# A change to a kernel

A Trainium2 kernel in raw Bass. Each change is traced through the code before it is run; then its result is given, and at the end why.

## The inputs

From the reference program:

~~~python
D_MODEL = 1024
BATCH = 1
SEQ = 1024
DEPTH = 2
Q_BLOCK = 128
NEG_INF = -1e30
MLA_HEADS = 8
MLA_Q_LORA = 256
MLA_KV_LORA = 128
MLA_NOPE_DIM = 64
MLA_ROPE_DIM = 32
MLA_V_DIM = 64
MLA_QK_DIM = MLA_NOPE_DIM + MLA_ROPE_DIM
ROPE_THETA = 10000.0
CONV_CHANNELS = 512
CONV_WIDTH = 31
MIX0_IN = MLA_Q_LORA + MLA_KV_LORA + MLA_ROPE_DIM + 2 * CONV_CHANNELS
MIX0_OUT = MLA_HEADS * MLA_V_DIM + CONV_CHANNELS
NSA_HEADS = 16
NSA_KV_GROUPS = 2
NSA_HEADS_PER_GROUP = NSA_HEADS // NSA_KV_GROUPS
NSA_HEAD_DIM = 64
NSA_KV_WIDTH = NSA_KV_GROUPS * NSA_HEAD_DIM
NSA_IN = NSA_HEADS * NSA_HEAD_DIM + 6 * NSA_KV_WIDTH + 3 * NSA_HEADS
CMP_BLOCK = 32
CMP_STRIDE = 16
CMP_HIDDEN = 128
SLC_BLOCK = 64
SLC_TOP_N = 8
WINDOW = 256
FORCE_SCORE = 1e4
MOE_GROUPS = 4
MOE_EXPERTS_PER_GROUP = 8
MOE_EXPERTS = MOE_GROUPS * MOE_EXPERTS_PER_GROUP
MOE_TOP_K = 2
MOE_HIDDEN = 256
MOE_ROW_BLOCK = 128
kernel_name = "hybrid_mla_conformer_nsa_hmoe"
~~~

The reference program's inputs, by name, type and shape:

~~~text
x: float32 [1, 1024, 1024]
positions: int32 [1, 1024]
norm_mix: float32 [2, 1024]
norm_ffn: float32 [2, 1024]
mix0_w_in: float32 [1, 1024, 1440]
mla_q_a_norm: float32 [1, 256]
mla_w_uq: float32 [1, 256, 768]
mla_kv_a_norm: float32 [1, 128]
mla_w_ukv: float32 [1, 128, 1024]
mla_q_norm: float32 [1, 96]
mla_k_norm: float32 [1, 96]
conv_dw_w: float32 [1, 31, 512]
conv_dw_b: float32 [1, 512]
conv_ln_g: float32 [1, 512]
conv_ln_b: float32 [1, 512]
mix0_w_out: float32 [1, 1024, 1024]
nsa_w_in: float32 [1, 1024, 1840]
nsa_q_norm: float32 [1, 64]
nsa_k_norm_cmp: float32 [1, 64]
nsa_k_norm_slc: float32 [1, 64]
nsa_k_norm_win: float32 [1, 64]
nsa_cmp_pe_k: float32 [1, 32, 64]
nsa_cmp_w1_k: float32 [1, 2048, 128]
nsa_cmp_w2_k: float32 [1, 128, 64]
nsa_cmp_pe_v: float32 [1, 32, 64]
nsa_cmp_w1_v: float32 [1, 2048, 128]
nsa_cmp_w2_v: float32 [1, 128, 64]
nsa_w_out: float32 [1, 1024, 1024]
moe_router_group: float32 [2, 1024, 4]
moe_router_group_b: float32 [2, 4]
moe_router_expert: float32 [2, 1024, 32]
moe_router_expert_b: float32 [2, 32]
moe_w_gate: float32 [2, 32, 1024, 256]
moe_w_up: float32 [2, 32, 1024, 256]
moe_w_down: float32 [2, 32, 256, 1024]
~~~

## The kernel

This version passes the check below. Parts that the changes do not touch are left out, as marked.

~~~python
from contextlib import ExitStack
import numpy as np
import concourse.bass as bass
from concourse import mybir
F32 = mybir.dt.float32
I32 = mybir.dt.int32
U32 = mybir.dt.uint32
ALU = mybir.AluOpType
ACT = mybir.ActivationFunctionType
X_AXIS = mybir.AxisListType.X
# ... lines 11 to 16 stand in the diff
RMS_EPS = 1e-6
LN_EPS = 1e-5
BIG = 1e30
MLA_HEADS = 8
Q_LORA = 256
KV_LORA = 128
NOPE = 64
ROPE = 32
HALF = ROPE // 2
V_DIM = 64
QK = NOPE + ROPE
LATENT = Q_LORA + KV_LORA + ROPE
CONV = 512
CONV_TILES = CONV // P
# ... lines 31 to 33 left out
class Phase:
# ... lines 35 to 44 left out
    def ps(self, name, shape=(P, BANK)):
        return self.stack.enter_context(self.nc.psum_tensor(f"{self.name}_{name}", list(shape), F32))
# ... lines 47 to 50 left out
def clear_semaphores(nc):
    numbers = sorted(set(Phase.numbers))
    ends = [n for n in numbers if n + 1 not in numbers]
    for first, last in zip([n for n in numbers if n - 1 not in numbers], ends):
        nc.gpsimd.sem_clear(range(first, last + 1))
# ... lines 56 to 59 left out
        self.eng, self.sem, self.n = eng, sem, 0
# ... lines 61 to 64 left out
def over(ap, shape):
    return ap.broadcast_to(list(shape))
# ... lines 67 to 83 left out
def norm_columns(nc, name, x_rows, gain_row, ident, h_cols, h_dram=None):
    with Phase(nc, name) as ph:
        gain = ph.sb("gain", [P, D])
        square = ph.sb("square", [P, 2, D])
        total = ph.sb("total", [P, TILES])
        mean = ph.sb("mean", [P, TILES])
        inv = ph.sb("inv", [P, TILES])
        rstd = ph.sb("rstd", [P, TILES])
        h_rows = ph.sb("h_rows", [P, 3, D])
        turn = [ph.ps(f"turn{i}") for i in range(8)]
# ... lines 94 to 97 left out
        GROUPS = 2
        def bank(t, g):
            return turn[(t * GROUPS + g) % 8]
        with nc.Block() as block:
# ... lines 102 to 111 left out
            def _(act):
                for t in range(TILES):
                    if t >= 2:
                        act.wait_ge(summed, t - 1)
                    act.activation(square[:, t % 2, :], x_rows[:, t, :], ACT.Square,
                                   accum_out=total[:, t:t + 1]).then_inc(summed, 1)
                act.wait_ge(own, 2)
                act.activation(rstd[:, :], inv[:, :], ACT.Sqrt).then_inc(rstd_ready, 1)
# ... lines 120 to 128 left out
            def _(dve):
                mine = Own(dve, own)
                dve.wait_ge(summed, TILES)
                mine.link(dve.tensor_scalar(mean[:, :], total[:, :], 1.0 / D, RMS_EPS, ALU.mult, ALU.add))
                mine.link(dve.reciprocal(inv[:, :], mean[:, :]))
# ... lines 134 to 166 left out
def mix0_input(nc, h_cols, w_in, w_in_here, latents, conv_out, A):
# ... lines 168 to 170 left out
    with Phase(nc, "mix0in") as ph:
# ... lines 172 to 175 left out
        bias = ph.sb("bias", [P, CONV_TILES])
# ... lines 177 to 182 left out
        with nc.Block() as block:
            @block.sync
            def _(sp):
                with nc.allow_non_contiguous_dma(reason="small weights, once"):
# ... lines 187 to 189 left out
                    sp.dma_start(bias[:, :], A["conv_dw_b"][0].rearrange("(c p) -> p c", p=P)).then_inc(small_here, 16)
# ... lines 191 to 221 left out
            def _(dve):
# ... lines 223 to 233 left out
                for ct in range(CONV_TILES):
                    dve.wait_ge(glu_ready, HALVES * (ct + 1))
                    for j in range(TAPS):
                        to = odd[:, :] if j % 2 else conv_out[:, ct, :]
# ... lines 238 to 255 left out
def conv_norm(nc, conv_out, ones, o_cols, A):
    HALVES = SEQ // BANK
    with Phase(nc, "convnorm") as ph:
# ... lines 259 to 262 left out
        inv = ph.sb("inv", [P, SEQ])
# ... lines 264 to 271 left out
        with nc.Block() as block:
# ... lines 273 to 312 left out
            def _(act):
# ... lines 314 to 316 left out
                for h in range(HALVES):
                    act.wait_ge(own, 2 * (h + 1))
                    act.activation(rstd[:, part(h)], inv[:, part(h)], ACT.Sqrt).then_inc(rstd_ready, 1)
                act.wait_ge(here, 32)
                act.wait_ge(sum_ready, 2 * HALVES)
                for n, (h, ct) in enumerate(units):
                    act.wait_ge(scaled, n + 1)
                    act.activation(centred[:, ct, part(h)], centred[:, ct, part(h)], ACT.Identity,
                                   bias=b[:, ct:ct + 1], scale=g[:, ct:ct + 1]).then_inc(affine, 1)
                    act.wait_ge(affine, n + 1)
                    act.activation(square[:, ct, part(h)], centred[:, ct, part(h)], ACT.Sigmoid).then_inc(sig_ready, 1)
def project_out(nc, name, o_cols, w_view, x_rows):
    HALVES = D // BANK
    with Phase(nc, name) as ph:
# ... lines 331 to 333 left out
        done, added = ph.sem("done"), ph.sem("added")
        with nc.Block() as block:
# ... lines 336 to 340 left out
            def _(pe):
                for n in range(HALVES * TILES):
# ... lines 343 to 345 left out
                    if n >= 8:
                        pe.wait_ge(added, n - 7)
# ... lines 348 to 352 left out
            def _(dve):
                for n in range(HALVES * TILES):
# ... lines 355 to 357 left out
                    dve.tensor_tensor(part, acc[n % 8][:, :], part, ALU.add).then_inc(added, 1)
def mla_inputs(nc, latents, q_cols, k_cols, v_rows, ident, A):
    HEADS2 = 2 * MLA_HEADS
    UP = MLA_HEADS * QK
    with Phase(nc, "mlain") as ph:
# ... lines 363 to 370 left out
        turns = ph.sb("turns", [P, TILES, HALF])
# ... lines 372 to 386 left out
        turn = [ph.ps(f"turn{i}") for i in range(3)]
# ... lines 388 to 392 left out
        GROUPS = HEADS2 // 4
        with nc.Block() as block:
# ... lines 395 to 416 left out
            def _(pe):
# ... lines 418 to 435 left out
                def columns(t):
                    pe.wait_ge(qk_ready, t + 1)
                    for g in range(GROUPS):
# ... lines 439 to 441 left out
                        for j in range(4):
                            last = pe.transpose(turn[n % 3][0:QK, j * P:(j + 1) * P], qk[:, t % 2, 4 * g + j, :], ident[:, :])
# ... lines 444 to 449 left out
            def head_columns(n):
                t, g = n // GROUPS, n % GROUPS
                to = q_cols if g < GROUPS // 2 else k_cols
                h = 4 * (g % (GROUPS // 2))
                return to[0:QK, h:h + 4, t * P:(t + 1) * P]
            @block.scalar
            def _(act):
                for t in range(TILES):
                    for part, (lo, hi) in enumerate(((0, Q_LORA), (Q_LORA, Q_LORA + KV_LORA))):
# ... lines 459 to 461 left out
                        act.activation(junk[:, part, 0:hi - lo], latents[:, t, lo:hi], ACT.Square,
# ... lines 463 to 465 left out
                def up(t):
# ... lines 467 to 476 left out
                    kv = kv_up[:, :].rearrange("p (h d) -> p h d", d=NOPE + V_DIM)
                    act.activation(qk[:, t % 2, MLA_HEADS:, 0:NOPE], kv[:, :, 0:NOPE], ACT.Copy).then_inc(qk_copied, 1)
                    act.activation(v_rows[:, t, :].rearrange("p (h d) -> p h d", d=V_DIM), kv[:, :, NOPE:],
# ... lines 480 to 485 left out
                def columns(t):
                    act.wait_ge(own, 3 + 2 * (t + 1))
                    act.activation(rstd[:, t % 2, :], ssum[:, t % 2, :], ACT.Sqrt).then_inc(rstd_ready, 1)
                    for g in range(0, GROUPS, 2):
                        n = GROUPS * t + g
                        act.wait_ge(turned, n + 1)
                        act.activation(head_columns(n), turn[n % 3][0:QK, :].rearrange("p (h n) -> p h n", h=4),
# ... lines 493 to 503 left out
            def _(dve):
# ... lines 505 to 510 left out
                mine.link(dve.reciprocal(lat_sum[:, :, :], lat_sum[:, :, :]))
                dve.wait_ge(here, HERE)
                def up(t):
# ... lines 514 to 516 left out
                    for part, (lo, hi) in enumerate(((0, Q_LORA), (Q_LORA, Q_LORA + KV_LORA))):
                        dve.scalar_tensor_tensor(out=lat_n[:, t % 2, lo:hi], in0=latents[:, t, lo:hi],
                                                 scalar=lat_rstd[:, part, t:t + 1], in1=lat_gain[:, lo:hi],
                                                 op0=ALU.mult, op1=ALU.mult).then_inc(lat_ready, 1)
                def reduce_angles():
# ... lines 522 to 526 left out
                    seq.link(dve.tensor_tensor(ang[:, :, :], over(pos[:, :].unsqueeze(2), (P, TILES, HALF)),
                                               over(freq[:, :].unsqueeze(1), (P, TILES, HALF)), ALU.mult))
                    seq.link(dve.tensor_scalar(turns[:, :, :], ang[:, :, :], float(1 / (2 * np.pi)), None, ALU.mult))
                    seq.link(dve.tensor_scalar(turns[:, :, :], turns[:, :, :], ROUND, None, ALU.add))
                    seq.link(dve.tensor_scalar(turns[:, :, :], turns[:, :, :], -ROUND, None, ALU.add))
                    for part in TURN:
                        seq.link(dve.scalar_tensor_tensor(out=ang[:, :, :], in0=turns[:, :, :], scalar=-float(part),
# ... lines 534 to 536 left out
                    seq.link(dve.tensor_scalar(turns[:, :, :], ang[:, :, :], float(np.pi / 2), -2 * float(np.pi), ALU.is_gt, ALU.mult))
                    seq.link(dve.scalar_tensor_tensor(out=shifted[:, :, :], in0=ang[:, :, :], scalar=float(np.pi / 2),
                                                      in1=turns[:, :, :], op0=ALU.add, op1=ALU.add))
                    dve.tensor_scalar(shifted[:, :, :], shifted[:, :, :], pi, -pi, ALU.min, ALU.max).then_inc(angles, 1)
                    dve.engine_nop().then_inc(angles, 1)
                def columns(t):
# ... lines 543 to 550 left out
                    mine.link(dve.reciprocal(ssum[:, b, :], ssum[:, b, :]))
                    dve.wait_ge(rstd_ready, t + 1)
                    rows = qk[:, b]
                    scaled.link(dve.tensor_tensor(rows, rows, over(rstd[:, b, :].unsqueeze(2), (P, HEADS2, QK)), ALU.mult))
                    for part in range(2):
                        half = qk[:, b, part * MLA_HEADS:(part + 1) * MLA_HEADS, :]
                        ins = dve.tensor_tensor(half, half, over(qk_gain[:, part:part + 1, :], (P, MLA_HEADS, QK)), ALU.mult)
# ... lines 558 to 565 left out
                    c, s = (over(m[:, t:t + 1, :], (P, HEADS2, HALF)) for m in (cos, sin))
# ... lines 567 to 575 left out
                    for g in range(1, GROUPS, 2):
                        n = GROUPS * t + g
                        dve.wait_ge(turned, n + 1)
                        dve.tensor_copy(head_columns(n), turn[n % 3][0:QK, :].rearrange("p (h n) -> p h n", h=4)
                                        ).then_inc(out_dve, 1)
                ang_own = ph.sem("ang_own")
                scaled = Own(dve, ph.sem("scaled"))
                for t in range(TILES + 1):
                    if t < TILES:
                        up(t)
                    if t == 0:
                        reduce_angles()
                    if t:
                        columns(t - 1)
def attend(nc, name, steps, o_cols, ident):
    S = len(steps)
# ... lines 592 to 597 stand in the diff
    WIDE = SEQ + (BR - 1) * WIN_BLOCKS * P
    groups = [[(r, lo, min(lo + 2, br["blocks"])) for r, br in enumerate(st["branches"])
# ... lines 600 to 606 stand in the diff
        probs = ph.sb("probs", [P, BUFS, 2, WIDE])
        turned_probs = ph.sb("probs_cols", [P, PT_BUFS, BANK])
        top = ph.sb("top", [P, BUFS, SUB])
        bias = ph.sb("bias", [P, BUFS, SUB])
# ... lines 611 to 618 stand in the diff
        def part(s, r, h):
            return probs[:, s % BUFS, h, AT[r]:AT[r] + steps[s]["branches"][r]["blocks"] * P]
        def scores_of(s, r, h):
            return s_ps[h][:, r * BANK:r * BANK + steps[s]["branches"][r]["blocks"] * P]
        def wait_copied(eng, n):
            if by_act[n]:
                eng.wait_ge(copied_act, act_count[n])
            else:
                eng.wait_ge(copied_dve, dve_count[n])
        def copy_group(eng, op, n, sem):
            s, r, lo, hi = flat[n]
            w = 2 * (hi - lo) * P
# ... lines 631 to 637 stand in the diff
                def score(s, r):
                    st, br = steps[s], steps[s]["branches"][r]
                    if s:
                        crowded = BR > 1 and (r == 1 or br["blocks"] * P > BANK)
                        pe.wait_ge(masked, SUB * s if r == 0 and crowded else SUB * (s - 1) + 2 if r == 0 else SUB * s)
                    if r == 1 and st["branches"][0]["blocks"] * P > BANK:
                        pe.wait_ge(masked, SUB * s + 2)
                    w = br["blocks"] * P
                    for lo in range(0, w, BANK):
                        hi = min(lo + BANK, w)
                        for h in range(2):
                            last = pe.matmul(scores_of(s, r, h)[:, lo:hi], st["q"][h], br["k"][h](lo, hi), start=True, stop=True)
                    last.then_inc(scored, 1)
# ... lines 651 to 681 stand in the diff
                        if n == first[s]:
# ... lines 683 to 696 stand in the diff
                def copy(to, source):
                    return act.activation(to, source, ACT.Copy)
                for s in range(AHEAD - 1):
                    for i in range(SUB):
                        exps(s, i // 2, i % 2)
                for s in range(S):
                    ahead = s + AHEAD - 1
                    done = 0
                    for j, n in enumerate(range(first[s], first[s + 1])):
                        if by_act[n]:
                            copy_group(act, copy, n, copied_act)
                        upto = SUB * (j + 1) // len(groups[s])
                        if ahead < S:
                            for i in range(done, upto):
                                exps(ahead, i // 2, i % 2)
                        done = upto
# ... lines 713 to 721 stand in the diff
            @block.vector
            def _(dve):
                def mask(s, i):
                    r, h = i // 2, i % 2
                    br = steps[s]["branches"][r]
                    dve.wait_ge(scored, BR * s + r + 1)
                    if s >= BUFS and i == 0:
# ... lines 729 to 776 stand in the diff
        causal = ph.sb("causal", [P, SEQ])
        zeroed, masked, cleared = ph.sem("zeroed"), ph.sem("masked"), ph.sem("cleared")
        halves = rows_to_clear.rearrange("(b p) (h n) -> b h p n", p=P, n=BANK)
        with nc.Block() as block:
            @block.sync
            def _(sp):
                sp.wait_ge(zeroed, 1)
                for b in range(halves.shape[0]):
                    for h in range(D // BANK):
                        sp.dma_start(halves[b, h], causal[:, 0:BANK]).then_inc(cleared, 16)
            @block.gpsimd
            def _(pool):
                pool.memset(causal[:, :], 0.0).then_inc(zeroed, 1)
                pool.wait_ge(zeroed, 1)
                pool.affine_select(out=causal[:, SEQ - P:], in_=causal[:, SEQ - P:], compare_op=ALU.is_ge, fill=-BIG,
                                   base=0, pattern=[[-1, P]], channel_multiplier=1).then_inc(masked, 1)
                pool.wait_ge(masked, 1)
        scale = QK ** -0.5
# ... lines 795 to 801 stand in the diff
                    branches=[dict(blocks=t + 1, mask=causal[:, SEQ - (t + 1) * P:], gate=None,
                                   k=[lambda lo, hi, h=h: k_cols[0:QK, h, lo:hi] for h in heads],
                                   v=[lambda b, h=h: v_rows[:, b, h * V_DIM:(h + 1) * V_DIM] for h in heads])]))
        attend(nc, "mlaatt", steps, o_cols, ident)
        nc.sync.wait_ge(cleared, 16 * halves.shape[0] * (D // BANK))
GROUPS = 4
PER_GROUP = 8
EXPERTS = GROUPS * PER_GROUP
TOP_K = 2
HIDDEN = 256
LOGITS = GROUPS + EXPERTS
MORE_BLOCKS = 15
BLOCKS = EXPERTS + MORE_BLOCKS
WEIGHT_BUFS = 4
COMBINE_BUFS = 8
# ... lines 817 to 824 left out
def route(nc, name, layer, h_cols, ident, ones, slots, gates, index, more, row_token, pool_sems, A):
    with Phase(nc, name) as ph:
        T, G4, E8 = TILES, GROUPS, PER_GROUP
        w = ph.sb("w", [P, CHUNKS, LOGITS])
        bias = ph.sb("bias", [P, LOGITS])
        before = ph.sb("before", [P, P])
# ... lines 831 to 860 left out
        logit_ps = ph.ps("logit_ps")
        rank_ps = ph.ps("rank_ps")
        count_ps = ph.ps("count_ps")
        index_ps = ph.ps("index_ps")
# ... lines 865 to 869 left out
        with nc.Block() as block:
            @block.sync
            def _(sp):
# ... lines 873 to 875 left out
                sp.dma_start(bias[:, 0:G4], A["moe_router_group_b"][layer].partition_broadcast(P)).then_inc(here, 16)
                sp.dma_start(bias[:, G4:], A["moe_router_expert_b"][layer].partition_broadcast(P)).then_inc(here, 16)
# ... lines 878 to 924 left out
            def _(dve):
                mine = Own(dve, own)
                def first_hot(to, values, top, codes, width):
                    mine.link(dve.tensor_reduce(top, values, X_AXIS, ALU.max))
                    mine.link(dve.tensor_tensor(to, values, over(top.unsqueeze(2), (P, T, width)), ALU.is_equal))
                    mine.link(dve.tensor_tensor(to, to, over(codes.unsqueeze(1), (P, T, width)), ALU.mult))
                    mine.link(dve.tensor_reduce(code[:, :], to, X_AXIS, ALU.max))
                    mine.link(dve.tensor_tensor(to, to, over(code[:, :].unsqueeze(2), (P, T, width)), ALU.is_equal))
# ... lines 933 to 935 left out
                mine.link(dve.tensor_tensor(logits[:, :, :], logit_ps[:, 0:T * LOGITS].rearrange("p (t n) -> p t n", t=T),
                                            over(bias[:, :].unsqueeze(1), (P, T, LOGITS)), ALU.add))
                group = logits[:, :, 0:G4]
                first_hot(group_hot[:, :, :], group, group_top[:, :], rank_code[:, E8 - G4:], G4)
                dve.tensor_tensor(shifted[:, :, :], group, over(group_top[:, :].unsqueeze(2), (P, T, G4)),
                                  ALU.subtract).then_inc(exps_ready, 1)
                mine.link(dve.tensor_tensor(picked[:, :, :, :], logits[:, :, G4:].rearrange("p t (g e) -> p t g e", g=G4),
                                            over(group_hot[:, :, :].unsqueeze(3), (P, T, G4, E8)), ALU.mult))
# ... lines 944 to 950 left out
                for k in range(TOP_K):
                    mine.link(dve.tensor_tensor(chosen[:, k], over(group_hot[:, :, :].unsqueeze(3), (P, T, G4, E8)),
                                                over(hot[:, k].unsqueeze(2), (P, T, G4, E8)), ALU.mult))
# ... lines 954 to 957 left out
                mine.link(dve.reciprocal(group_weight[:, :], group_weight[:, :]))
                mine.link(dve.tensor_scalar(share[:, :], ratio[:, :], 1.0, None, ALU.add))
                mine.link(dve.reciprocal(share[:, :], share[:, :]))
# ... lines 961 to 969 left out
                total = count[:, T, :]
# ... lines 971 to 1195 left out
def combine(nc, name, x_rows, slots, gates, y_dram, pool_sems):
    BUFS = COMBINE_BUFS
    with Phase(nc, name) as ph:
        rows = ph.sb("rows", [P, BUFS, D])
        here = pool_sems["y"]
        added = ph.sem("added")
        with nc.Block() as block:
            @block.gpsimd
            def _(pool):
                for n in range(TOP_K * TILES):
                    t, k = n // TOP_K, n % TOP_K
                    if n >= BUFS:
                        pool.wait_ge(added, n - BUFS + 1)
                    pool.indirect_dma_start(out=rows[:, n % BUFS, :], out_offset=None, in_=y_dram,
                                            in_offset=bass.IndirectOffsetOnAxis(ap=slots[:, k, t:t + 1].bitcast(U32), axis=0)
                                            ).then_inc(here[n % BUFS], 16)
            @block.vector
            def _(dve):
                for n in range(TOP_K * TILES):
                    t, k = n // TOP_K, n % TOP_K
                    dve.wait_ge(here[n % BUFS], 16 * (n // BUFS + 1))
                    if k:
                        dve.wait_ge(added, n)
                    dve.scalar_tensor_tensor(out=x_rows[:, t, :], in0=rows[:, n % BUFS, :], scalar=gates[:, k, t:t + 1],
                                             in1=x_rows[:, t, :], op0=ALU.mult, op1=ALU.add).then_inc(added, 1)
# ... lines 1221 to 1243 left out
KV_GROUPS = 2
# ... lines 1245 to 1253 left out
N_CMP = (SEQ - CMP_BLOCK) // CMP_STRIDE + 1
SLC_BLOCK = 64
N_SLC = SEQ // SLC_BLOCK
WINDOW = 256
WIN_BLOCKS = WINDOW // P + 1
FORCE_SCORE = 1e4
SLOPES = [float(np.float32(2.0 ** (-8.0 * (h + 1) / NSA_HEADS))) for h in range(NSA_HEADS)]
# ... lines 1261 to 1271 left out
def nsa_inputs(nc, h_cols, w_in, w_in_here, q_cols, k_cols, v_rows, cmp_cols, gates, ident, A):
    HEADS = NSA_HEADS + 2 * KV_GROUPS
# ... lines 1274 to 1278 left out
    with Phase(nc, "nsain") as ph:
# ... lines 1280 to 1283 left out
        total = ph.sb("total", [P, HEADS])
# ... lines 1285 to 1288 left out
        turn = [ph.ps(f"turn{i}") for i in range(3)]
# ... lines 1290 to 1293 left out
        with nc.Block() as block:
# ... lines 1295 to 1341 left out
            def column_place(t, g):
                to, b = (q_cols, 4 * g) if g < 2 else (k_cols, 0)
                return to[:, b:b + 4, t * P:(t + 1) * P]
            @block.scalar
            def _(act):
# ... lines 1347 to 1367 left out
                def columns(t):
# ... lines 1369 to 1371 left out
                    act.activation(rstd[:, t % 2, :], total[:, :], ACT.Sqrt).then_inc(rstd_ready, 1)
# ... lines 1373 to 1382 left out
                flat = gates[:, :, :, :].rearrange("p h r t -> p (h r t)")
                act.activation(flat, flat, ACT.Sigmoid)
            @block.vector
            def _(dve):
# ... lines 1387 to 1390 left out
                def columns(t):
# ... lines 1392 to 1395 left out
                    dve.tensor_reduce(total[:, :], square[:, :, :], X_AXIS, ALU.add).then_inc(reduced, 1)
# ... lines 1397 to 1410 left out
                    dve.tensor_copy(column_place(t, 1), turn[1][:, :].rearrange("p (h n) -> p h n", h=4)).then_inc(out_dve, 1)
                for t in range(N):
                    columns(t)
def compress(nc, cmp_cols, k_cmp_pair, v_cmp_pair, ident, A):
    KINDS = ("k", "v")
    with Phase(nc, "cmp") as ph:
# ... lines 1417 to 1420 left out
        bias = ph.sb("bias", [P, 2])
# ... lines 1422 to 1425 left out
        total = ph.sb("total", [N_CMP, KV_GROUPS])
# ... lines 1427 to 1432 left out
        turn = ph.ps("turn")
# ... lines 1434 to 1436 left out
        with nc.Block() as block:
# ... lines 1438 to 1483 left out
            def _(act):
                for k in range(2):
                    act.wait_ge(cubic_ready, k + 1)
                    act.activation(cube[:, k], cube[:, k], ACT.Sigmoid, scale=float(2 * np.sqrt(2 / np.pi))).then_inc(sig_ready, 1)
                act.wait_ge(mean_ready, 1)
                act.activation(rstd[:, :], total[:, :], ACT.Sqrt).then_inc(rstd_ready, 1)
            @block.vector
            def _(dve):
# ... lines 1492 to 1514 left out
                dve.reciprocal(total[:, :], total[:, :]).then_inc(mean_ready, 1)
# ... lines 1516 to 1526 left out
def nsa_masks(nc, near, window, near_cmp, seen_cmp, fixed, free, slopes, A):
    ends = slice(CMP_BLOCK - 1, SEQ, CMP_STRIDE)
    with Phase(nc, "masks") as ph:
# ... lines 1530 to 1534 left out
        with nc.Block() as block:
# ... lines 1536 to 1541 left out
            def _(dve):
# ... lines 1543 to 1546 left out
                for t in range(TILES):
                    at, width = causal_at(t), (t + 1) * P
# ... lines 1549 to 1552 left out
                    first = max(t + 1 - WIN_BLOCKS, 0) * P
# ... lines 1554 to 1556 left out
            def _(pool):
# ... lines 1558 to 1571 left out
                for t in range(TILES):
                    pool.wait_ge(dist, 3 * (t + 1))
                    at, width = causal_at(t), (t + 1) * P
                    hide(near[:, at + width - P:at + width], 0, [[-1, P]], -BIG)
                    first = max(t + 1 - WIN_BLOCKS, 0) * P
# ... lines 1577 to 1584 left out
def compressed(nc, q_cols, k_cmp_pair, v_cmp_pair, near_cmp, seen_cmp, fixed, free, gates, near, chosen, o_all, ident):
# ... lines 1586 to 1589 left out
    with Phase(nc, "cmpatt") as ph:
# ... lines 1591 to 1595 left out
        top = ph.sb("top", [P, TILES, 2])
        total = ph.sb("total", [P, TILES, 2])
# ... lines 1598 to 1602 left out
        s_ps = [ph.ps(f"s_ps{i}", (P, 2 * BANK)) for i in range(2)]
        t_ps = [ph.ps(f"t_ps{i}") for i in range(2)]
        o_ps = [ph.ps(f"o_ps{i}") for i in range(2)]
        (cleared, scored, taken, own, shifted, exped, weighted, p_ready, gated, added, turned, copied, valued, out_ready) = (
            ph.sem(n) for n in ("cleared", "scored", "taken", "own", "shifted", "exped", "weighted", "p_ready", "gated",
                                "added", "turned", "copied", "valued", "out_ready"))
        with nc.Block() as block:
            @block.gpsimd
            def _(pool):
# ... lines 1612 to 1614 left out
                for i in range(PAIRS):
# ... lines 1616 to 1619 left out
                    pool.tensor_tensor(p_gated[:, b, :, :, 0:W], e[:, b, :, :, 0:W], over(weight[:, b].unsqueeze(3), SHAPE),
                                       ALU.mult).then_inc(gated, 1)
                    pool.wait_ge(p_ready, i + 1)
                    for h in range(2):
                        if i or h:
                            pool.wait_ge(added, 2 * i + h)
                        pool.tensor_tensor(total_of, total_of, p[:, b, :, h, 0:W], ALU.add).then_inc(added, 1)
            @block.tensor
            def _(pe):
# ... lines 1629 to 1637 left out
                for i in range(PAIRS):
                    b = i % 2
                    pe.wait_ge(gated, i + 1)
                    for half in range(2):
                        if i:
                            pe.wait_ge(copied, 2 * (i - 1) + half + 1)
                        for j in range(4):
                            last = pe.transpose(t_ps[half][:, j * P:(j + 1) * P],
# ... lines 1646 to 1649 left out
                    for half in range(2):
# ... lines 1651 to 1653 left out
                        pe.matmul(o_ps[half][:, :], v_cmp_pair[:, i // PER_GROUP_PAIRS].rearrange("p h d -> p (h d)"),
                                  p_cols[:, b, half * BANK:(half + 1) * BANK], start=True, stop=True).then_inc(valued, 1)
            @block.scalar
            def _(act):
                def exps(i):
                    act.wait_ge(shifted, i + 1)
                    for h in range(2):
                        act.activation(e[:, i % 2, :, h, 0:W], e[:, i % 2, :, h, 0:W], ACT.Exp, scale=SLOPES[2 * i + h]).then_inc(exped, 1)
                exps(0)
                for i in range(PAIRS):
                    for half in range(2):
# ... lines 1665 to 1667 left out
                        act.activation(p_cols[:, i % 2, half * BANK:(half + 1) * BANK], t_ps[half][:, :], ACT.Copy).then_inc(copied, 1)
                    if i + 1 < PAIRS:
                        exps(i + 1)
                    for half in range(2):
                        act.wait_ge(valued, 2 * i + half + 1)
                        act.activation(o_all[:, i * SEQ + half * BANK:i * SEQ + (half + 1) * BANK], o_ps[half][:, :],
                                       ACT.Copy).then_inc(out_ready, 1)
            @block.vector
            def _(dve):
                mine = Own(dve, own)
                def shift(i):
# ... lines 1679 to 1684 left out
                    dve.tensor_tensor(rows, s_ps[b][:, :].rearrange("p (t h w) -> p t h w", t=TILES, h=2)[:, :, :, 0:W],
                                      over(near_cmp[:, :, :].unsqueeze(2), SHAPE), ALU.add).then_inc(taken, 1)
                    dve.wait_ge(taken, i + 1)
                    mine.link(dve.tensor_reduce(top[:, :, :], rows, X_AXIS, ALU.max))
                    dve.tensor_tensor(rows, rows, over(top[:, :, :].unsqueeze(3), SHAPE), ALU.subtract).then_inc(shifted, 1)
                def normalise(i):
# ... lines 1691 to 1693 left out
                    mine.link(dve.tensor_tensor(e[:, b, 0, :, 0:W], e[:, b, 0, :, 0:W], over(seen_cmp[:, :].unsqueeze(1), (P, 2, W)), ALU.mult))
                    mine.link(dve.tensor_reduce(total[:, :, :], rows, X_AXIS, ALU.add))
                    mine.link(dve.tensor_scalar(total[:, :, :], total[:, :, :], 1e-20, None, ALU.max))
                    mine.link(dve.reciprocal(total[:, :, :], total[:, :, :]))
                    dve.tensor_tensor(weight[:, b], total[:, :, :], gates[:, 2 * i:2 * i + 2, 0, :].rearrange("p h t -> p t h"),
                                      ALU.mult).then_inc(weighted, 1)
                    if i >= 2:
                        dve.wait_ge(added, 2 * (i - 1))
                    dve.tensor_tensor(p[:, b, :, :, 0:W], rows, over(total[:, :, :].unsqueeze(3), SHAPE), ALU.mult).then_inc(p_ready, 1)
                def choose(g):
# ... lines 1704 to 1717 left out
                    to = chosen if g == 0 else near
                    for t in range(TILES):
                        at, n = causal_at(t), (t + 1) * P // SLC_BLOCK
                        dve.tensor_tensor(to[:, at:at + n * SLC_BLOCK].rearrange("p (j k) -> p j k", j=n),
                                          near[:, at:at + n * SLC_BLOCK].rearrange("p (j k) -> p j k", j=n),
                                          over(rest[:, t, 0:n].unsqueeze(2), (P, n, SLC_BLOCK)), ALU.add).then_inc(own, 1)
                    mine.n += TILES
                    dve.wait_ge(own, mine.n)
                shift(0)
                for i in range(PAIRS):
                    if i + 1 < PAIRS:
                        shift(i + 1)
                    normalise(i)
                    if i == PER_GROUP_PAIRS:
                        dve.wait_ge(added, 2 * PER_GROUP_PAIRS)
                        choose(0)
                dve.wait_ge(added, 2 * PAIRS)
                choose(1)
def nsa_attention(nc, q_cols, k_cols, v_rows, chosen, window, slopes, gates, o_all, ident):
    halves = (slice(0, HD), slice(HD, 2 * HD))
    steps = []
# ... lines 1739 to 1745 stand in the diff
                q=[q_cols[rows, pair * SEQ + t * P:pair * SEQ + (t + 1) * P] for rows in halves],
                scale=(SLOPES[2 * pair], SLOPES[2 * pair + 1]), minus=slopes[:, 2 * pair:2 * pair + 2, 1],
                out=o_all[:, pair * SEQ + t * P:pair * SEQ + (t + 1) * P], add=True,
                branches=[
                    dict(blocks=t + 1, mask=chosen[g][:, at:at + (t + 1) * P],
                         gate=[gates[:, 2 * pair + h, 1, t:t + 1] for h in range(2)],
                         k=[lambda lo, hi, rows=rows, g=g: k_cols[rows, g, lo:hi] for rows in halves],
                         v=[lambda b, mine=mine: v_rows[:, b, 0, mine]] * 2),
                    dict(blocks=t + 1 - start, mask=window[:, t, 0:(t + 1 - start) * P],
                         gate=[gates[:, 2 * pair + h, 2, t:t + 1] for h in range(2)],
                         k=[lambda lo, hi, rows=rows, start=start, g=g: k_cols[rows, KV_GROUPS + g, start * P + lo:start * P + hi]
                            for rows in halves],
                         v=[lambda b, start=start, mine=mine: v_rows[:, start + b, 1, mine]] * 2)]))
    attend(nc, "nsaatt", steps, o_all, ident)
def layer1(nc, A, x_rows, ident, x_dram):
    q_cols = x_rows
    x_view = x_dram.rearrange("(t p) d -> p t d", p=P)
    with Phase(nc, "layer1") as ph:
# ... lines 1764 to 1768 left out
        with Phase(nc, "l1a") as early:
            cmp_cols = early.sb("cmp_cols", [P, 2, SEQ])
            with Phase(nc, "l1b") as first:
                h_cols = first.sb("h_cols", [P, CHUNKS, SEQ])
                w_in = first.sb("w_in", [P, CHUNKS, NSA_IN])
                w_here, x_kept = first.sem("w_here"), first.sem("x_kept")
# ... lines 1775 to 1800 left out
def layer0(nc, A, x_rows, ident, ones, rows_to_clear):
    with Phase(nc, "layer0") as ph:
# ... lines 1803 to 1817 left out
        v_rows = ph.sb("v_rows", [P, TILES, MLA_HEADS * V_DIM])
# ... lines 1819 to 1858 left out
~~~

## The check

Each version is built for the chip and then run in the instruction-level simulator with its race detector on. The run must end, and the outputs must be finite and agree with the reference within bounds. A version can fail by a data race, a semaphore race, a deadlock, NaN or inf, wrong values, a read of memory that it has not written, or a refusal by the build. The simulator fills memory that was never written with NaN and refuses most reads of bytes that still belong to an earlier tile. The race detector takes semaphore waits and drains, with what follows from them, as order. Queue order serves between TensorE's matmuls and transposes, except in the row-tile case below; on another engine it does not order a compute instruction's write after an earlier compute instruction's read, whatever the distance. It also counts as data races, when nothing orders them, two engines on one PSUM bank and 32-partition quadrant, reads included; two matmuls from different row tiles of one tiling mode into one bank and quadrant; and two Pool instructions in which different Q7 cores both read or both write the same 16 partitions, the cores being counted from each operand's start partition. A wait on an engine's compute instruction covers its earlier compute instructions. Most reads of SBUF or PSUM bytes last written under another tensor's name are refused, padding included.

## Change 1, to the kernel above

~~~diff
--- before.py
+++ after.py
@@ -11,6 +11,7 @@
 P = 128
 SEQ = 1024
 TILES = SEQ // P
+TILE_ORDER = (0, 7, 1, 6, 2, 5, 3, 4)
 D = 1024
 CHUNKS = D // P
 BANK = 512
@@ -592,6 +593,7 @@
     BUFS = 4
     PT_BUFS = 4
     AHEAD = 3
+    TURNS = 3
     BR = len(steps[0]["branches"])
     SUB = 2 * BR
     AT = (0, SEQ)
@@ -600,7 +602,7 @@
                for lo in range(0, br["blocks"], 2)] for st in steps]
     first = np.cumsum([0] + [len(g) for g in groups]).tolist()
     flat = [(s, *g) for s, gs in enumerate(groups) for g in gs]
-    by_act = [n % 3 == 0 for n in range(len(flat))]
+    by_act = [n % 3 != 2 for n in range(len(flat))]
     act_count = np.cumsum(by_act).tolist()
     dve_count = [n + 1 - c for n, c in enumerate(act_count)]
     with Phase(nc, name) as ph:
@@ -611,8 +613,8 @@
         total = ph.sb("total", [P, BUFS, SUB])
         inv = ph.sb("inv", [P, BUFS, SUB])
         s_ps = [ph.ps(f"scores{h}", (P, 2 * BANK)) for h in range(2)]
-        t_ps = [ph.ps(f"turn{i}") for i in range(2)]
-        o_ps = [ph.ps(f"values{i}") for i in range(2)]
+        t_ps = [ph.ps(f"turn{i}") for i in range(TURNS)]
+        o_ps = ph.ps("values")
         (scored, masked, bias_ready, exp_done, inv_ready, scaled, turned, copied_act, copied_dve, valued, added) = (
             ph.sem(n) for n in ("scored", "masked", "bias", "exp", "inv", "scaled", "turned", "copied_act",
                                 "copied_dve", "valued", "added"))
@@ -631,7 +633,7 @@
             eng.wait_ge(turned, n + 1)
             if n >= PT_BUFS:
                 eng.wait_ge(valued, n - PT_BUFS + 1)
-            op(turned_probs[:, n % PT_BUFS, 0:w], t_ps[n % 2][:, 0:w]).then_inc(sem, 1)
+            op(turned_probs[:, n % PT_BUFS, 0:w], t_ps[n % TURNS][:, 0:w]).then_inc(sem, 1)
         with nc.Block() as block:
             @block.tensor
             def _(pe):
@@ -651,31 +653,30 @@
                 def turn(n):
                     s, r, lo, hi = flat[n]
                     pe.wait_ge(scaled, SUB * s + 2 * (r + 1))
-                    if n >= 2:
-                        wait_copied(pe, n - 2)
+                    if n >= TURNS:
+                        wait_copied(pe, n - TURNS)
                     for h in range(2):
                         for b in range(lo, hi):
-                            last = pe.transpose(t_ps[n % 2][:, (h * (hi - lo) + b - lo) * P:(h * (hi - lo) + b - lo + 1) * P],
+                            last = pe.transpose(t_ps[n % TURNS][:, (h * (hi - lo) + b - lo) * P:(h * (hi - lo) + b - lo + 1) * P],
                                                 part(s, r, h)[:, b * P:(b + 1) * P], ident[:, :])
                     last.then_inc(turned, 1)
                 def value(n):
                     s, r, lo, hi = flat[n]
                     br = steps[s]["branches"][r]
                     wait_copied(pe, n)
-                    if n == first[s] and s >= 2:
-                        pe.wait_ge(added, s - 1)
+                    if n == first[s] and s:
+                        pe.wait_ge(added, s)
                     for b in range(lo, hi):
                         for h in range(2):
                             at = (h * (hi - lo) + b - lo) * P
-                            last = pe.matmul(o_ps[s % 2][h * V_DIM:(h + 1) * V_DIM, 0:P], br["v"][h](b),
+                            last = pe.matmul(o_ps[h * V_DIM:(h + 1) * V_DIM, 0:P], br["v"][h](b),
                                              turned_probs[:, n % PT_BUFS, at:at + P],
                                              start=(r == 0 and b == 0), stop=(r == BR - 1 and b == br["blocks"] - 1))
                     last.then_inc(valued, 1)
                 for s in range(AHEAD):
                     for r in range(BR):
                         score(s, r)
-                turn(0)
-                turn(1)
+                turns = 0
                 for n in range(len(flat)):
                     s = flat[n][0]
                     if s + AHEAD < S:
@@ -683,14 +684,15 @@
                             score(s + AHEAD, 0)
                         if BR > 1 and n == first[s] + len(groups[s]) // 2:
                             score(s + AHEAD, 1)
+                    while turns < min(n + TURNS, len(flat)) and flat[turns][0] <= s + 1:
+                        turn(turns)
+                        turns += 1
                     value(n)
-                    if n + 2 < len(flat):
-                        turn(n + 2)
             @block.scalar
             def _(act):
                 def exps(s, r, h):
-                    if r == 0 and h == 0:
-                        act.wait_ge(bias_ready, s + 1)
+                    if h == 0:
+                        act.wait_ge(bias_ready, BR * s + r + 1)
                     b, i = s % BUFS, 2 * r + h
                     act.activation(part(s, r, h), part(s, r, h), ACT.Exp, bias=bias[:, b, i:i + 1], scale=steps[s]["scale"][h],
                                    accum_out=total[:, b, i:i + 1]).then_inc(exp_done, 1)
@@ -713,9 +715,10 @@
             @block.gpsimd
             def _(pool):
                 for s in range(S):
-                    pool.wait_ge(inv_ready, s + 1)
                     for i in range(SUB):
                         r, h = i // 2, i % 2
+                        if h == 0:
+                            pool.wait_ge(inv_ready, BR * s + r + 1)
                         gate = steps[s]["branches"][r]["gate"]
                         pool.tensor_scalar(part(s, r, h), part(s, r, h), inv[:, s % BUFS, i:i + 1],
                                            1.0 if gate is None else gate[h], ALU.mult, ALU.mult).then_inc(scaled, 1)
@@ -729,48 +732,55 @@
                         dve.wait_ge(turned, first[s - BUFS + 1])
                     dve.tensor_tensor_reduce(part(s, r, h), scores_of(s, r, h), br["mask"], 1.0, -3e38, ALU.add, ALU.max,
                                              top[:, s % BUFS, i:i + 1]).then_inc(masked, 1)
-                def biased(s):
-                    dve.wait_ge(masked, SUB * (s + 1))
-                    b = s % BUFS
+                def biased(s, r):
+                    dve.wait_ge(masked, SUB * s + 2 * (r + 1))
+                    b, at = s % BUFS, slice(2 * r, 2 * r + 2)
                     if steps[s]["minus"] is None:
-                        dve.tensor_scalar(bias[:, b, :], top[:, b, :], -steps[s]["scale"][0], None, ALU.mult).then_inc(bias_ready, 1)
+                        dve.tensor_scalar(bias[:, b, at], top[:, b, at], -steps[s]["scale"][0], None, ALU.mult).then_inc(bias_ready, 1)
                     else:
-                        dve.tensor_tensor(bias[:, b, :].rearrange("p (r h) -> p r h", h=2), top[:, b, :].rearrange("p (r h) -> p r h", h=2),
-                                          over(steps[s]["minus"].unsqueeze(1), (P, BR, 2)), ALU.mult).then_inc(bias_ready, 1)
-                def inverse(s):
-                    dve.wait_ge(exp_done, SUB * (s + 1))
-                    dve.reciprocal(inv[:, s % BUFS, :], total[:, s % BUFS, :]).then_inc(inv_ready, 1)
+                        dve.tensor_tensor(bias[:, b, at], top[:, b, at], steps[s]["minus"], ALU.mult).then_inc(bias_ready, 1)
+                def inverse(s, r):
+                    dve.wait_ge(exp_done, SUB * s + 2 * (r + 1))
+                    b, at = s % BUFS, slice(2 * r, 2 * r + 2)
+                    dve.reciprocal(inv[:, b, at], total[:, b, at]).then_inc(inv_ready, 1)
                 def add(s):
                     dve.wait_ge(valued, first[s + 1])
                     to = steps[s]["out"]
                     if steps[s]["add"]:
-                        dve.tensor_tensor(to, o_ps[s % 2][:, 0:P], to, ALU.add).then_inc(added, 1)
+                        dve.tensor_tensor(to, o_ps[:, 0:P], to, ALU.add).then_inc(added, 1)
                     else:
-                        dve.tensor_copy(to, o_ps[s % 2][:, 0:P]).then_inc(added, 1)
+                        dve.tensor_copy(to, o_ps[:, 0:P]).then_inc(added, 1)
+                LAST = BR - 1
                 for s in range(AHEAD):
                     for i in range(SUB):
                         mask(s, i)
-                    biased(s)
-                    if s:
-                        inverse(s - 1)
+                    for r in range(BR):
+                        if s < AHEAD - 1 or r < LAST:
+                            biased(s, r)
+                    if s == 1:
+                        for r in range(BR):
+                            inverse(0, r)
+                for r in range(LAST):
+                    inverse(1, r)
                 for s in range(S):
                     G = len(groups[s])
                     for j, n in enumerate(range(first[s], first[s + 1])):
-                        if s + AHEAD < S:
-                            if j == 0:
-                                mask(s + AHEAD, 0)
-                                mask(s + AHEAD, 1)
-                            if BR > 1 and j == G // 2:
-                                mask(s + AHEAD, 2)
-                                mask(s + AHEAD, 3)
+                        if j == 0 and s:
+                            add(s - 1)
                         if not by_act[n]:
                             copy_group(dve, dve.tensor_copy, n, copied_dve)
-                        if j == 0 and s:
-                            add(s - 1)
-                    if s + AHEAD < S:
-                        biased(s + AHEAD)
-                    if s + AHEAD - 1 < S:
-                        inverse(s + AHEAD - 1)
+                        if j == 0:
+                            if s + 2 < S:
+                                biased(s + 2, LAST)
+                            if s + 1 < S:
+                                inverse(s + 1, LAST)
+                        if s + AHEAD < S:
+                            for i in range(SUB * j // G, SUB * (j + 1) // G):
+                                mask(s + AHEAD, i)
+                                if i == 2:
+                                    biased(s + AHEAD, 0)
+                        if BR > 1 and j == min((G + 1) // 2, G - 1) and s + 2 < S:
+                            inverse(s + 2, 0)
                 add(S - 1)
 def mla_attention(nc, q_cols, k_cols, v_rows, o_cols, ident, rows_to_clear):
     with Phase(nc, "mla") as ph:
@@ -795,7 +805,7 @@
         steps = []
         for pair in range(MLA_HEADS // 2):
             heads = (2 * pair, 2 * pair + 1)
-            for t in range(TILES):
+            for t in TILE_ORDER:
                 steps.append(dict(
                     q=[q_cols[0:QK, h, t * P:(t + 1) * P] for h in heads], scale=(scale, scale), minus=None,
                     out=o_cols[:, pair * SEQ + t * P:pair * SEQ + (t + 1) * P], add=False,
@@ -1739,7 +1749,7 @@
     for pair in range(PAIRS):
         g = pair * KV_GROUPS // PAIRS
         mine = slice(g * HD, (g + 1) * HD)
-        for t in range(TILES):
+        for t in TILE_ORDER:
             start = max(t + 1 - WIN_BLOCKS, 0)
             at = causal_at(t)
             steps.append(dict(
~~~

### Trace

1. The diff, in order.
- `TILE_ORDER` is a permutation of 0..7. `TURNS = 3`.
- `by_act` sends n%3 of 0 and 1 to ScalarE and 2 to VectorE.
- `t_ps` grows to three banks and `o_ps` shrinks to one.
- `copy_group` and `turn` index `n % TURNS`; `turn` waits on copy n-3.
- `value` waits `added >= s` and writes the single `o_ps`.
- The PE loop issues turns in a `while`, bounded by n+3 and by step s+1.
- `exps` waits `bias_ready` per branch; Pool waits `inv_ready` per branch.
- `biased` and `inverse` work on columns 2r:2r+2 of `top`, `bias`, `total`, `inv`.
- VectorE's prologue and main loop are reordered.
- Both step lists use `TILE_ORDER`.

2. PSUM space. `s_ps` is 2 tensors of 2 banks = 4, `t_ps` 3, `o_ps` 1: total 8 banks, the trn2 count per the Trainium skill's PSUM page. No SBUF tensor grows. Fits.

3. Does the tile order break anything positional? `out`, `q`, `mask` and `gate` are all indexed by t, not by step number. `groups`, `first` and `flat` are rebuilt from the steps. G per step is now 1,4,1,4,2,3,2,3 for MLA (BR=1) and 2,6,2,6,4,5,4,5 for NSA (BR=2: one or two window groups).

4. Score banks under jumps of size. NSA step 1 (t=7): r0 covers both banks of each head, r1 sits in bank 1. `score(1,0)` is crowded and waits masked 4, all of step 0. `score(1,1)` also waits `SUB * s + 2` = 6, its own r0 masks. Step 2 (t=1), r0 is bank 0 only and waits masked 6, both r0 masks of step 1; a pending r1 mask reads bank 1. `score(2,1)` waits 8. No shared bank. MLA always waits 2s, every mask of the previous step. The two NSA row halves go to separate `s_ps[h]` tensors, so row tiles never share a bank.

5. Transposes. `turn(3)` overwrites bank 0 after `wait_copied(pe, 0)`; `turn(n)` after copy n-3. The counts come from `act_count` and `dve_count`: n=0,1 give act 1,2; n=2 gives dve 1; n=3 gives act 3. Right for either copier. `turned_probs` slot n%4 is rewritten after `valued >= n - 3`, which is value(n-4). Concurrent ACT and DVE copies read different banks. `w` covers exactly what 2*(hi-lo) transposes wrote. Closed.

6. Single `o_ps`. `value(first[s])` waits `added >= s`, so `add(s-1)` has finished reading; `add(s-1)` waits `valued >= first[s]`. PE and VectorE never overlap on the bank. `start` at r=0,b=0 occurs for each h, on partitions 0-63 and 64-127, separate quadrants, so neither clear affects the other head.
Does it deadlock? VectorE does `add(s-1)` at j=0 before the copy. PE must finish value(first[s]-1), whose `while` may want turn(first[s]+1), in step s. For NSA G=2 that is branch 1 and needs inverse(s,1), issued at j=0 of step s-1. For MLA it needs inverse(s,0), also at step s-1, j=0. Both precede the add.

7. Order of `bias_ready`, NSA. Prologue: (0,0),(0,1),(1,0),(1,1),(2,0). Main s=0, j=0: (2,1); after mask(3,2): (3,0). Then s=1, j=0: (3,1). Waits `BR * s + r + 1` match this sequence. `i == 2` is met once for every G, since the ranges SUB*j//G tile 0..3. MLA: 0, 1, then step s+2 at j=0; also matching. `biased` waits `SUB * s + 2 * (r + 1)`, covering the two masks it reads.

8. Order of `inv_ready`. NSA: (0,0),(0,1),(1,0) in the prologue, (1,1) at s=0 j=0, (2,0) mid-step, (2,1) at s=1 j=0. MLA: 0 in the prologue, then s+1 at each j=0. Pool's waits match. At the end, s+2<S and s+1<S stop after covering S-1: the last NSA inverse(S-1,0) comes from s=S-3 and inverse(S-1,1) from s=S-2.

9. Can the new mid-step inverse hang? With G=5 it sits at j=3 and waits exps (s+2,0) for both heads. ScalarE reaches two exps at j=2, since 4*3//5 = 2, after copies of local 0..2. PE turned those by local 0, before value(first[s]). The exps need bias (s+2,0) from the previous step. G=6: inverse at j=3, ACT at j=2. G=4: j=2 against j=1. G=2: j=1 against j=0. All available.

10. Masks against score branch 1. G=5 masks 0,1,2,3 fall at j=1,2,3,4. PE at local 2 waits mask 1 of step s+3 if its r0 exceeds a bank. VectorE's j=2 copy needs turned first+3 at most, and turns through first+3 were issued at local 1. Mask 2 at j=3 needs `score(s+3,1)` from PE local 2, which needs value(first+1) and hence copies at local 1 or lower. G=6: masks 0,1 at j=1,2 before PE local 3; mask 2 at j=4. G=4: 0,1 at j=0,1; PE local 2. G=2: 0,1 at j=0, PE local 1. No cycle.

11. First MLA trip. G=1, so PE at n=0 issues `score(3,0)`, then turns 0,1,2, where 1 and 2 belong to step 1 and need scaled 4. VectorE at s=0 j=0 (n=0 is ACT's) does biased(2,0) and then inverse(1,0), which waits exp_done 4 from ACT's prologue. Pool follows. Masks (3,0),(3,1) wait scored 4, issued before the turns. Moves on. At the tail the `min(..., len(flat))` bound ends the turns.

12. Reuse of slots. mask(s+3,·) writes probs slot (s-1)%4 after `turned >= first[s]`. Its `top` slot was read by biased(s-1,·); VectorE has since waited exp_done for inverse(s-1), and ACT waited that bias. `bias` slots are safe by the same exp wait. exps(s+2) rewrites `total` slot s-2 after a later `bias_ready`, which covers inverse(s-2,·). inverse(s+2,0) rewrites `inv` slot s-2: the add at j=0 waited valued first[s], through PE's scaled wait to Pool. At the tail, where no mask runs, the same add still gives that order.

13. Split branches running together: ACT writes `total` columns 2:4 while VectorE reads 0:2; Pool scales branch 0 while exp works on branch 1. Columns and probs regions (AT 0 and 1024) are disjoint. Every `total`, `inv` and `bias` column is written before its reader. `steps[s]["minus"]` is [P,2] fp32 against [P,2] outputs, legal on VectorE. `o_ps[:, 0:P]` is the only PSUM input of its add.

14. Weighing. No count, bank, slot or wait order fails in the traced trips. The riskiest new access is the lone `o_ps` bank, shared by consecutive steps; it closes with `pe.wait_ge(added, s)` and the add moved in front of the copy. The next is the per-branch `inverse(s + 2, 0)`, closed by the ACT schedule in step 9. The forecast is a pass.

Verdict before the run: it passes the check (chance of passing: 93 in 100).

### Result

The version passed the check. It also gave the right result on a Trainium2 chip.

## Why change 1 passed

A near version failed with a data race:

~~~text
PsumBankConflict: PSUM bank conflict (core 0): PE WRITE(mlaatt_values) and the earlier DVE READ(mlaatt_values) both use PSUM bank 7, partitions 0-31, and nothing orders them: the earlier instruction is DVE instruction #359 and engine PE is only synchronized with DVE instructions through #356.
Prior Instruction I-3169 : DVE TensorCopy wait:S[mlaatt_valued]>=1 out=[dt.float32@layer0_o_cols_set:[[8192, 128], [1, 128]]] in=[dt.float32@mlaatt_values_set:[[512, 128], [1, 128]]]  update:S[mlaatt_added]++1
[cut]
~~~

From that version to this one (the hunks that bear on the fault; 4 others are left out):

~~~diff
--- before.py
+++ after.py
@@ -615,6 +615,5 @@
         s_ps = [ph.ps(f"scores{h}", (P, 2 * BANK)) for h in range(2)]
         t_ps = [ph.ps(f"turn{i}") for i in range(TURNS)]
-        o_bank = ph.ps("values")
-        o_ps = [o_bank[:, i * P:(i + 1) * P] for i in range(2)]
+        o_ps = ph.ps("values")
         (scored, masked, bias_ready, exp_done, inv_ready, scaled, turned, copied_act, copied_dve, valued, added) = (
             ph.sem(n) for n in ("scored", "masked", "bias", "exp", "inv", "scaled", "turned", "copied_act",
@@ -666,10 +665,10 @@
                     br = steps[s]["branches"][r]
                     wait_copied(pe, n)
-                    if n == first[s] and s >= 2:
-                        pe.wait_ge(added, s - 1)
+                    if n == first[s] and s:
+                        pe.wait_ge(added, s)
                     for b in range(lo, hi):
                         for h in range(2):
                             at = (h * (hi - lo) + b - lo) * P
-                            last = pe.matmul(o_ps[s % 2][h * V_DIM:(h + 1) * V_DIM, :], br["v"][h](b),
+                            last = pe.matmul(o_ps[h * V_DIM:(h + 1) * V_DIM, 0:P], br["v"][h](b),
                                              turned_probs[:, n % PT_BUFS, at:at + P],
                                              start=(r == 0 and b == 0), stop=(r == BR - 1 and b == br["blocks"] - 1))
@@ -749,7 +748,7 @@
                     to = steps[s]["out"]
                     if steps[s]["add"]:
-                        dve.tensor_tensor(to, o_ps[s % 2], to, ALU.add).then_inc(added, 1)
+                        dve.tensor_tensor(to, o_ps[:, 0:P], to, ALU.add).then_inc(added, 1)
                     else:
-                        dve.tensor_copy(to, o_ps[s % 2]).then_inc(added, 1)
+                        dve.tensor_copy(to, o_ps[:, 0:P]).then_inc(added, 1)
                 LAST = BR - 1
                 for s in range(AHEAD):
~~~

The place most likely to break was the single `values` bank. TensorE writes it for every step and VectorE reads it in `add`. `value` now waits `pe.wait_ge(added, s)` at each step's first group. The matmuls of step s therefore start only after `add(s-1)` has finished reading, while `add` itself waits `valued >= first[s + 1]`.

The near version also had one bank, `o_bank`, but split off two 128-column slices of it and kept the wait meant for two banks: `if n == first[s] and s >= 2`, `added >= s - 1`. At step 1 TensorE wrote the second slice with no wait on `add(0)`. The message shows this: a PE write to `mlaatt_values` against the DVE TensorCopy that waits `mlaatt_valued>=1`, both in bank 7, partitions 0-31. PE was synchronized only through DVE #356, and the copy is #359.

Disjoint columns do not help. The rule comes from the message and from the Trainium skill's PSUM page: two engines must be kept apart by bank and quadrant, not by address. The pass confirms that the moved `add(s - 1)` and the bounded `while` close no cycle. Whether the stricter wait would deadlock without those moves was not run.

The trace in hindsight. The forecast was right. Step 6 decided it: it pairs `added >= s` with `valued >= first[s]` and then checks that `add(s-1)` cannot wait on a turn that lacks its inverse. Steps 3 and 7 to 11 support it with the counts for `bias_ready` and `inv_ready`, the group sizes 1,4,1,4,2,3,2,3 and 2,6,2,6,4,5,4,5, and the mid-step inverse. The result settles the doubts over a cycle through the per-branch inverse, slot reuse and the eight PSUM banks.

To carry over. When double-buffered PSUM outputs are folded into one bank, check that the writer's first matmul of each step waits for the reader's previous evacuation, even if the columns are disjoint. Then recheck that the reader reaches that evacuation without needing work the writer issues later.
